# Prefetch point of the gate rows in the Strassen loop of the GLA-branch output projection

A Trainium2 kernel in Tile, reviewed for correctness before it was run.

## The reference

~~~python
import functools
import jax, jax.numpy as jnp
from jax import lax
import numpy as np
D_MODEL = 1024
BATCH = 1
SEQ = 1024
DEPTH = 1
DEC_BATCH = 1
DEC_SEQ = 32
PAST_LEN = 512
CHUNK = 64
H_A = 4
DK_A = 128
DV_A = 256
GATE_RANK = 16
GATE_TAU = 16.0
H_B = 8
HD_B = 64
BAND_CHUNKS = 8
REL_CLIP = 128
D_FF = 2816
CONV_W = 3
PLE_DIM = 256
EPS = 1e-6
QK_A = H_A * DK_A
V_A = H_A * DV_A
W_B = H_B * HD_B
REACH = BAND_CHUNKS * CHUNK
IN_SIZES = (QK_A, QK_A, V_A, V_A, GATE_RANK, W_B, W_B, W_B, D_MODEL, D_MODEL)
N_IN = sum(IN_SIZES)
kernel_name = 'hybrid_gla_chunkband_stream_step'
def rms_norm(x, g):
    xf = x.astype(jnp.float32)
    y = xf * lax.rsqrt(jnp.mean(xf * xf, axis=-1, keepdims=True) + EPS) * g.astype(jnp.float32)
    return y.astype(x.dtype)
def split_cols(z):
    idx = np.cumsum(IN_SIZES)[:-1].tolist()
    return jnp.split(z, idx, axis=-1)
def gla_branch(q, k, v, r, alr, w_a2, b_a2, g_gla, s0, block):
    B, T, _ = q.shape
    n = T // block
    f32 = jnp.float32
    log_a = jax.nn.log_sigmoid((alr @ w_a2 + b_a2).astype(f32)) / GATE_TAU
    def to_blocks(t, e):
        return t.astype(f32).reshape(B, n, block, H_A, e).transpose(1, 0, 3, 2, 4)
    qb = to_blocks(q, DK_A) * DK_A ** -0.5
    kb = to_blocks(k, DK_A)
    vb = to_blocks(v, DV_A)
    ab = to_blocks(log_a, DK_A)
    mask = jnp.tril(jnp.ones((block, block), dtype=bool))[:, :, None]
    def step(S, inp):
        qi, ki, vi, ai = inp
        b = jnp.cumsum(ai, axis=2)
        decay = jnp.exp(jnp.where(mask, b[:, :, :, None, :] - b[:, :, None, :, :], -jnp.inf))
        scores = jnp.einsum('bhic,bhjc,bhijc->bhij', qi, ki, decay)
        o = (jnp.einsum('bhij,bhjv->bhiv', scores, vi)
             + jnp.einsum('bhic,bhcv->bhiv', qi * jnp.exp(b), S))
        bl = b[:, :, -1]
        S = (jnp.exp(bl)[..., None] * S
             + jnp.einsum('bhjc,bhjv->bhcv', ki * jnp.exp(bl[:, :, None] - b), vi))
        return S, o
    s_fin, o = lax.scan(step, s0.astype(f32), (qb, kb, vb, ab))
    o = o.transpose(1, 0, 3, 2, 4).reshape(B, T, H_A, DV_A)
    o = o * lax.rsqrt(jnp.mean(o * o, axis=-1, keepdims=True) + EPS)
    o = o.reshape(B, T, V_A) * g_gla.astype(f32)
    o = o.astype(q.dtype) * jax.nn.silu(r)
    return o, s_fin.astype(s0.dtype)
def band_attend(q, k, v, q_pos, k_pos, rel_bias):
    s = jnp.einsum('bqhe,bkhe->bhqk', q, k).astype(jnp.float32) * HD_B ** -0.5
    rel = jnp.clip(q_pos[:, None] - k_pos[None, :], -REL_CLIP, REL_CLIP) + REL_CLIP
    bias = rel_bias.astype(jnp.float32)[:, rel]
    qc = q_pos // CHUNK
    kc = k_pos // CHUNK
    vis = ((k_pos[None, :] >= 0) & (kc[None, :] <= qc[:, None])
           & (kc[None, :] >= qc[:, None] - BAND_CHUNKS))
    s = jnp.where(vis, s + bias, -jnp.inf)
    p = jax.nn.softmax(s, axis=-1)
    return jnp.einsum('bhqk,bkhe->bqhe', p.astype(v.dtype), v)
def attn_prompt(q, k, v, rel_bias):
    B, T, _ = q.shape
    qh = q.reshape(B, T, H_B, HD_B)
    kh = k.reshape(B, T, H_B, HD_B)
    vh = v.reshape(B, T, H_B, HD_B)
    pad = ((0, 0), (REACH, 0), (0, 0), (0, 0))
    kp = jnp.pad(kh, pad)
    vp = jnp.pad(vh, pad)
    def one_chunk(c):
        start = c * CHUNK
        qc = lax.dynamic_slice_in_dim(qh, start, CHUNK, axis=1)
        kc = lax.dynamic_slice_in_dim(kp, start, REACH + CHUNK, axis=1)
        vc = lax.dynamic_slice_in_dim(vp, start, REACH + CHUNK, axis=1)
        q_pos = start + jnp.arange(CHUNK, dtype=jnp.int32)
        k_pos = start - REACH + jnp.arange(REACH + CHUNK, dtype=jnp.int32)
        return band_attend(qc, kc, vc, q_pos, k_pos, rel_bias)
    o = lax.map(one_chunk, jnp.arange(T // CHUNK, dtype=jnp.int32))
    o = o.transpose(1, 0, 2, 3, 4).reshape(B, T, W_B)
    keep = min(REACH, T)
    return o, kh[:, T - keep:], vh[:, T - keep:]
def attn_sample(q, k, v, rel_bias, cache_k, cache_v):
    B, T, _ = q.shape
    qh = q.reshape(B, T, H_B, HD_B)
    kh = k.reshape(B, T, H_B, HD_B)
    vh = v.reshape(B, T, H_B, HD_B)
    lc = cache_k.shape[1]
    k_all = jnp.concatenate([cache_k.astype(kh.dtype), kh], axis=1)
    v_all = jnp.concatenate([cache_v.astype(vh.dtype), vh], axis=1)
    k_pos = jnp.concatenate([PAST_LEN - lc + jnp.arange(lc, dtype=jnp.int32),
                             PAST_LEN + jnp.arange(T, dtype=jnp.int32)])
    q_pos = PAST_LEN + jnp.arange(T, dtype=jnp.int32)
    o = band_attend(qh, k_all, v_all, q_pos, k_pos, rel_bias)
    return o.reshape(B, T, W_B), kh, vh
def conv_ffn(h, conv_s0, w_up, conv_w, conv_b, w_down):
    T = h.shape[1]
    a, g = jnp.split(h @ w_up, [D_FF], axis=-1)
    gx = jnp.concatenate([conv_s0.astype(g.dtype), g], axis=1)
    gc = conv_b + sum(conv_w[i] * gx[:, i:i + T] for i in range(CONV_W))
    y = (jax.nn.gelu(gc) * a) @ w_down
    return y, gx[:, T:]
def layer_forward(x, pe, attn_fn, gla_s0, gla_block, conv_s0, w):
    (g_pre_mix, w_in, w_a2, b_a2, g_gla, rel_bias, w_br_a, w_br_b, w_out, g_post_mix,
     g_pre_ffn, w_up, conv_w, conv_b, w_down, g_post_ffn,
     g_pre_ple, w_ple_gate, w_ple, g_post_ple) = w
    h = rms_norm(x, g_pre_mix)
    qa, ka, va, ra, alr, qb, kb, vb, ga, gb = split_cols(h @ w_in)
    oa, s_gla = gla_branch(qa, ka, va, ra, alr, w_a2, b_a2, g_gla, gla_s0, gla_block)
    ob, k_rows, v_rows = attn_fn(qb, kb, vb, rel_bias)
    mix = (jax.nn.sigmoid(ga) * (oa @ w_br_a) + jax.nn.sigmoid(gb) * (ob @ w_br_b)) @ w_out
    x = x + rms_norm(mix, g_post_mix)
    f, conv_new = conv_ffn(rms_norm(x, g_pre_ffn), conv_s0, w_up, conv_w, conv_b, w_down)
    x = x + rms_norm(f, g_post_ffn)
    gate = jax.nn.sigmoid(rms_norm(x, g_pre_ple) @ w_ple_gate)
    x = x + rms_norm(gate * (pe @ w_ple), g_post_ple)
    return x, k_rows, v_rows, s_gla, conv_new
def setup_inputs(seed: int = 0) -> dict:
    key = jax.random.key(seed)
    ks = iter(jax.random.split(key, 32))
    nrm = lambda shape, scale: scale * jax.random.normal(next(ks), shape, jnp.float32)
    gain = lambda shape: 1.0 + nrm(shape, 0.01)
    lc = min(REACH, PAST_LEN)
    return {
        'x_prompt': nrm((BATCH, SEQ, D_MODEL), 1.0),
        'x_sample': nrm((DEC_BATCH, DEC_SEQ, D_MODEL), 1.0),
        'cache_attn_k': nrm((DEPTH, DEC_BATCH, lc, H_B, HD_B), 1.0),
        'cache_attn_v': nrm((DEPTH, DEC_BATCH, lc, H_B, HD_B), 1.0),
        'state_gla': nrm((DEPTH, DEC_BATCH, H_A, DK_A, DV_A), 1.0),
        'state_conv': nrm((DEPTH, DEC_BATCH, CONV_W - 1, D_FF), 1.0),
        'p_prompt': nrm((DEPTH, BATCH, SEQ, PLE_DIM), 1.0),
        'p_sample': nrm((DEPTH, DEC_BATCH, DEC_SEQ, PLE_DIM), 1.0),
        'g_pre_mix': gain((DEPTH, D_MODEL)),
        'w_in': nrm((DEPTH, D_MODEL, N_IN), D_MODEL ** -0.5),
        'w_a2': nrm((DEPTH, GATE_RANK, QK_A), GATE_RANK ** -0.5),
        'b_a2': nrm((DEPTH, QK_A), 0.1),
        'g_gla': gain((DEPTH, V_A)),
        'rel_bias': nrm((DEPTH, H_B, 2 * REL_CLIP + 1), 0.1),
        'w_br_a': nrm((DEPTH, V_A, D_MODEL), V_A ** -0.5),
        'w_br_b': nrm((DEPTH, W_B, D_MODEL), W_B ** -0.5),
        'w_out': nrm((DEPTH, D_MODEL, D_MODEL), D_MODEL ** -0.5),
        'g_post_mix': gain((DEPTH, D_MODEL)),
        'g_pre_ffn': gain((DEPTH, D_MODEL)),
        'w_up': nrm((DEPTH, D_MODEL, 2 * D_FF), D_MODEL ** -0.5),
        'conv_w': nrm((DEPTH, CONV_W, D_FF), CONV_W ** -0.5),
        'conv_b': nrm((DEPTH, D_FF), 0.02),
        'w_down': nrm((DEPTH, D_FF, D_MODEL), D_FF ** -0.5),
        'g_post_ffn': gain((DEPTH, D_MODEL)),
        'g_pre_ple': gain((DEPTH, D_MODEL)),
        'w_ple_gate': nrm((DEPTH, D_MODEL, D_MODEL), D_MODEL ** -0.5),
        'w_ple': nrm((DEPTH, PLE_DIM, D_MODEL), PLE_DIM ** -0.5),
        'g_post_ple': gain((DEPTH, D_MODEL)),
    }
def reference(x_prompt, x_sample, cache_attn_k, cache_attn_v, state_gla, state_conv,
              p_prompt, p_sample, g_pre_mix, w_in, w_a2, b_a2, g_gla, rel_bias,
              w_br_a, w_br_b, w_out, g_post_mix, g_pre_ffn, w_up, conv_w, conv_b,
              w_down, g_post_ffn, g_pre_ple, w_ple_gate, w_ple, g_post_ple):
    bp = x_prompt.shape[0]
    ts = x_sample.shape[1]
    yp, ys = x_prompt, x_sample
    kp_l, vp_l, sp_l, cp_l, ks_l, vs_l, ss_l, cs_l = [], [], [], [], [], [], [], []
    for l in range(DEPTH):
        w = (g_pre_mix[l], w_in[l], w_a2[l], b_a2[l], g_gla[l], rel_bias[l], w_br_a[l],
             w_br_b[l], w_out[l], g_post_mix[l], g_pre_ffn[l], w_up[l], conv_w[l],
             conv_b[l], w_down[l], g_post_ffn[l], g_pre_ple[l], w_ple_gate[l], w_ple[l],
             g_post_ple[l])
        yp, kp, vp, sp, cp = layer_forward(
            yp, p_prompt[l], attn_prompt,
            jnp.zeros((bp, H_A, DK_A, DV_A), jnp.float32), CHUNK,
            jnp.zeros((bp, CONV_W - 1, D_FF), yp.dtype), w)
        ys, ks, vs, ss, cs = layer_forward(
            ys, p_sample[l],
            functools.partial(attn_sample, cache_k=cache_attn_k[l], cache_v=cache_attn_v[l]),
            state_gla[l], ts, state_conv[l], w)
        kp_l.append(kp); vp_l.append(vp); sp_l.append(sp); cp_l.append(cp)
        ks_l.append(ks); vs_l.append(vs); ss_l.append(ss); cs_l.append(cs)
    return (yp, ys,
            jnp.stack(kp_l), jnp.stack(vp_l), jnp.stack(sp_l), jnp.stack(cp_l),
            jnp.stack(ks_l), jnp.stack(vs_l), jnp.stack(ss_l), jnp.stack(cs_l))
_drawn_inputs = setup_inputs
def setup_inputs(seed=0):
    import zlib
    import numpy as np
    out = dict(_drawn_inputs(seed))
    spreads = {}
    factors = {'g_pre_mix': 3.649,
     'g_gla': 36.903,
     'rel_bias': 19.592,
     'g_post_mix': 35.787,
     'g_pre_ffn': 32.343,
     'conv_b': 21.021,
     'g_post_ffn': 196.482,
     'g_pre_ple': 193.336,
     'g_post_ple': 200.0,
     'cache_attn_k': 8.0,
     'cache_attn_v': 8.0,
     'state_conv': 4.205}
    for name, (base, spread) in spreads.items():
        noise = np.random.default_rng([zlib.crc32(name.encode()), seed]).standard_normal(out[name].shape)
        drawn = base * np.exp(spread * noise) if base else spread * noise
        out[name] = __import__('jax').numpy.asarray(drawn.astype(out[name].dtype))
    for name, factor in factors.items():
        out[name] = (out[name] * factor).astype(out[name].dtype)
    return out
~~~

## The kernel before

This version deadlocked:

~~~text
DeadlockException: Deadlock detected!
Tile ev_1694_10669 (needed by I-10671, InstDMACopy from kernel.py::1564) is waiting for a slot of tag 'ev' of pool 'eb' (bufs=4); all of that tag's slots are held by ev_1687_10603, ev_1688_10604, ev_1689_10605, ev_1693_10668.
Tile raw_1708_10831 (needed by I-10832, InstDMACopy from kernel.py::1502) is waiting for a slot of tag 'raw' of pool 'wp' (bufs=2); all of that tag's slots are held by raw_1695_10672, raw_1703_10755.
If the tiles on a line above must be live at the same time, raise bufs= for their tag or give some of them another tag.
  line 2693, in kernel: with tile.TileContext(nc, schedule_with_timeline_sim=True) as tc:
~~~

Parts that the change does not touch are left out, as marked.

~~~python
import contextlib
import itertools
import numpy as np
import concourse.bass as bass
import concourse.bacc as bacc
import concourse.tile as tile
from concourse import mybir
from concourse.bass_utils import run_bass_kernel_spmd
from concourse.masks import make_identity
F32 = mybir.dt.float32
F32R = mybir.dt.float32r
U8 = mybir.dt.uint8
AF = mybir.ActivationFunctionType
ALU = mybir.AluOpType
P = 128
D = 1024
KT = 8
NP = 1024
NS = 32
T = NP + NS
CHUNKS = ((0, 352), (352, 704), (704, 1056))
NC = len(CHUNKS)
CW = max(b - a for a, b in CHUNKS)
DFF = 2816
FT = 22
EPS = 1e-6
TAU = 16.0
NEG = -3.0e38
G_PRE_MIX, G_GLA, G_POST_MIX, G_PRE_FFN, G_POST_FFN, G_PRE_PLE, G_POST_PLE = range(0, 56, 8)
B_A2, CONV_W, CONV_B = 56, 60, 126
N_VEC = 148
Q0, K0, V0, R0, QB0, KB0, VB0, GA0, GB0 = 0, 4, 8, 16, 24, 28, 32, 36, 44
MODE = 4
WARM = 8
LATE = 4
DVESQ = 1
MS = 1
EVB = 5
XB = 6
XFIRST = 0
PLE_DVE = (1,)
B_BUFS = 1
PS_BAND = (2, 4, 1)
BAND_GATES = (1, 1, 1, 0)
GLA_GATES = (0, 0, 1, 3)
GA_DENSE = 4
POOL_ADD = (0, 2, 4, 5, 6)
POOL_RES = (1, 5)
HP_D = 1
HP_G = 1
HP_O = 1
HP_Y = 1
POOL_SQN = (2, 3, 4, 5, 6)
POOL_SQG = ()
POOL_SQD = ()
POOL_SQO = ()
DVE_LO = (5,)
DVE_LO_O = (1, 3, 5, 7)
QSL = 2
KLL = 0
KLC = 0
NORM = 2
NORME = 0
KHC = 2
PSL = None
LOW_N = 50
LOW_G = 0
LOW_U = 0
LOW_K = 0
LOW_V = 0
SAMP = 0
NS_START = 0
NS_Z = ()
NS_N = (0, 2)
NS_GLA = 1
NS_LAST = 0
ALR3 = 1
NSE = 0
ORD = 'qkvv'
ORD0 = 'vvqk'
HPF = 1
SK = 1
U_BUFS = 12
LAST_STEPS = (1, 1, 1, 1, 1, 1, 1, 0)
ROWS = {19: ((1, 0),), 20: ((1, 1), (1, 2)), 21: ((1, 3), (1, 4)), 22: ((1, 5), (1, 6)), 23: ((1, 7), (1, 8)), 0: ((0, 9),), 1: ((0, 10),)}
ROWS0 = {0: ((0, 4), (0, 5)), 1: ((0, 6),), 2: ((0, 7), (0, 8)), 3: ((0, 9),), 4: ((0, 10),)}
AHEAD = (0, 1, 2, 3, 5, 6, 7, 9, 10, 11, 13, 14, 15, 17, 18, 19)
WS_ENG = (0, 0, 0, 0)
WL_ENG = (0, 0, 0, 0, 0, 0, 0)
Z_BUFS = 2
RES_BUFS = 4
OUT_STEPS = ((1, 1, 1, 2, 2, 2, 2, 1), (1, 1, 2, 2, 2, 1, 1, 1))
UP_STEPS = (1, 1, 1, 1, 0, 1, 0, 1) + (1,) * 12
# ... lines 94 to 97 left out
CVS = 0
SUM_ENG = 2
LO_ENG = 2
def emit(tc, a):
# ... lines 102 to 108 left out
    def pool(name, bufs=1, side="left"):
        return tc.alloc_tile_pool(name=name, bufs=bufs, side=side, reuse_waits="tile")
    def tl(p, shape, dt=F32, tag=None, bufs=None):
        tag = tag or nm("t")
        kw = {} if bufs is None else {"bufs": bufs}
        return p.tile(list(shape), dt, name=nm(tag), tag=tag, **kw)
    psum = tc.alloc_tile_pool(name="psum", bufs=1, space=bass.MemoryType.PSUM, reuse_waits="tile")
    banks = [6, 2, 0]
    dram = tc.alloc_tile_pool(name="dram", bufs=1, space=bass.MemoryType.DRAM)
# ... lines 118 to 121 left out
    def repsum(spec):
        nonlocal psum
        psum.release()
        psum = tc.alloc_tile_pool(name=nm("psum"), bufs=1, space=bass.MemoryType.PSUM, reuse_waits="tile")
# ... lines 126 to 232 left out
    HT, HC = T // 2, T // 4
    one, two = slice(0, HT), slice(HT, T)
    HK = KT // 2
# ... lines 236 to 367 left out
    S = {0: [lambda: p_split(1)], 2: [lambda: x_square(one, 0)], 3: [lambda: p_split(2), lambda: x_square(one, 1)],
# ... lines 369 to 374 left out
    PLE = [(n, c) for c in range(NC) for n in range(3)] + [(n, c) for n in range(3, KT) for c in range(NC)]
# ... lines 376 to 420 left out
    N = {(0, 0): [lambda: x_low(one, 3), alr_weights, lambda: x_square(two, 3)], (0, 2): [lambda: x_add(two, 2), lambda: first_split(3)],
# ... lines 422 to 491 left out
    XIN = {n: [lambda k, s, t=t, u=u, o=h.start: t[:, u.start + k, o + s.start : o + s.stop] for t in (xh, xl)]
# ... lines 493 to 500 left out
    def in_strassen(n1, n2, f, d1, d2, gain=None):
# ... lines 502 to 532 left out
        X = ps_pair()
        X_ = X[:, :, :HC]
# ... lines 535 to 542 left out
        Y = ps_pair()
        Y_ = Y[:, :, :HC]
        mul(Y, weight(s2), "t2", True, True)
        ve.tensor_tensor(c12, p1, Y_, op=ALU.add)
        Z = ps_pair()
        Z_ = Z[:, :, :HC]
        mul(Z, weight(s1), "t1", True, True)
        ve.tensor_tensor(q, p1, Z_, op=ALU.add)
        if not lead:
            mul(X, weight(a12), "b21", False, True)
            ac.activation(c11, X_, AF.Copy)
        s3 = plus(a11, a21, ALU.subtract)
        mul(Y, weight(s3), "t3", False, True)
        ve.tensor_tensor(c22, q, Y_, op=ALU.add)
        s4 = plus(a12, s2, ALU.subtract)
# ... lines 558 to 605 left out
    B, HA, X, R, S = {}, {}, {}, {}, {}
# ... lines 607 to 657 left out
    OB, GB = {}, {}
    FIRST = len(tiles) - 3
# ... lines 660 to 1003 left out
    WORK = [w for hp in range(4) for hd in range(2) for w in band_head(hp, hd)]
    NW = len(WORK) // 8
# ... lines 1006 to 1047 left out
    SEGS = [(0, 256), (256, 256), (512, 256), (768, 288)]
# ... lines 1049 to 1298 left out
    HD = FT // 2
# ... lines 1300 to 1302 left out
    WSUMS = ((quarter_of(1, 0), quarter_of(1, 1)), (d_ws[0], quarter_of(0, 0)), (quarter_of(0, 0), quarter_of(1, 0)), (d_ws[1], quarter_of(0, 1)))
# ... lines 1304 to 1461 left out
    output_copies(15)
    output_turns(15)
    results(15)
    while fill["at"] < len(units):
        if fill["at"] == len(units) - 1 and fill["now"] is None:
            split_tile()
        piece()
        flush()
    repsum((3, 1, 2))
    gp.release()
    gc.release()
    ev.release()
    ev = eb
    evb[0] = 4
    gb = {n: evt() for n in (4, 5, 6)}
    sx = pool("sx", side="right")
    op = pool("op", side="right")
    oa = {kt: [tl(op, [P, T], F32R, tag=f"oa{kt}{x}") for x in "hl"] for kt in (4, 5, 6, 7, 0, 1, 2, 3)}
    XO = {n: [[t[:, h] for t in oa[r + k]] for k in range(HK)] for n, r, h in (("b11", 0, one), ("b21", HK, one), ("b22", HK, two), ("t4", 0, two))}
    def raw_row(k):
        return oa[k][1].bitcast(F32)
    def split_both(n, k, t):
        split_hi_lo(*XO[n][k], t)
    wsp = {}
    def branch_half(key, t, eng=po):
        h, l = wsp[key] = [tl(wp, [P, HK, P], F32R, tag=x, bufs=4) for x in ("whi", "wlo")]
        ac.activation(h, t, AF.Copy)
        eng.tensor_tensor(l, t, h, op=ALU.subtract)
    raws, order_w = {}, []
    def weight_of(n, m):
        if n == "b":
            return a["w_br_b"][3, :, HK * (m % 2) : HK * (m % 2) + HK].rearrange("p k c -> p (k c)")
        if n[0] == "a":
            return branch_quarter(int(n[1]) - 1, int(n[2]) - 1, m)
        return d_wa[m, :, int(n[1])]
    def weights_load(i):
        if i < len(order_w) and order_w[i] not in raws:
            raw = tl(wp, [P, KT, P], tag="raw", bufs=2)
            for j, u in enumerate(order_w[i : i + 2]):
                raws[u] = raw[:, HK * j : HK * j + HK]
                dma.dma_start(raws[u].rearrange("p k c -> p (k c)"), weight_of(*u))
    for n in (4, 5, 6):
        dma.dma_start(gb[n], d_gb[n])
        if n == 4:
            for k in range(HK):
                dma.dma_start(raw_row(k), d_oa[k])
    for r in (two, one):
        for k in range(HK):
            dma.dma_start(raw_row(HK + k)[:, r], d_oa[HK + k, :, r])
    def branch_b(n, c):
        h, l = [t[n % 2] for t in FB] if n < 6 else wsp["b", n]
        s = chunk(c)
        ps = (BK[1 + c % 2][:, 0] if BK else ps_mm())[:, : s.stop - s.start]
        product(ps, [h], [l], [(k, k) for k in range(HK)], lambda k: OB["h"][:, k, s], lambda k: OB["l"][:, k, s])
        def evac():
            g = gb[n]
            ve.tensor_tensor(g[:, s], ps, g[:, s], op=ALU.mult)
            if n == KT - 1:
                ve.tensor_tensor(g[:, s], g[:, s], pairs_[HK - 1].g[1][:, s], op=ALU.add)
                split_hi_lo(mh[:, n, s], ml[:, n, s], g[:, s])
            elif c == NC - 1:
                dma.dma_start(d_tb[n], g)
        return evac
    sums = {}
    BK = None
    FB = fill["w"].pop(FIRST + 2)
    def first_sum(k):
        r = raw_row(k)
        sums[k] = tl(sx, [P, HT], tag="n", bufs=4)
        po.tensor_tensor(sums[k], r[:, one], r[:, two], op=ALU.subtract)
    def first_split(k):
        split_both("b11", k, raw_row(k)[:, one])
    def t1_split(k):
        split_both("t1", k, sums[k])
    def t2_split(k):
        ve.scalar_tensor_tensor(sums[k], sums[k], -1.0, raw_row(HK + k)[:, two], op0=ALU.mult, op1=ALU.subtract)
        split_both("t2", k, sums[k])
    thirds = {}
    def third_sum(k):
        t = thirds[k] = tl(sx, [P, HT], tag="t", bufs=1)
        po.tensor_tensor(t, raw_row(HK + k)[:, two], raw_row(k)[:, two], op=ALU.subtract)
    def b22_split(k):
        split_both("b22", k, raw_row(HK + k)[:, two])
    def t3_split(k):
        split_both("t3", k, thirds[k])
    def t4_sum(k):
        ve.scalar_tensor_tensor(sums[k], sums[k], -1.0, raw_row(HK + k)[:, one], op0=ALU.mult, op1=ALU.subtract)
    def b21_split(k):
        split_both("b21", k, raw_row(HK + k)[:, one])
    def t4_split(k):
        split_both("t4", k, sums[k])
    def half_tile():
        return tl(sx, [P, HT], tag="n", bufs=4)
    class Pair:
        pass
    pairs_ = {}
    def pair_load(m):
        q = pairs_[m] = Pair()
        q.m, q.x, q.v, q.w = m, BK[0 if m % 2 else 3], BK[2], BK[1]
        q.g = [evt() for i in range(2)]
        q.parts = [t[:, h] for t in (evt(), evt()) for h in (one, two)] if m == 0 else []
        for i in range(2):
            dma.dma_start(q.g[i], d_ga[m + HK * i])
    def pair_gate(m):
        q = pairs_[m]
        for i in range(2):
            if m + HK * i >= GA_DENSE:
                ac.activation(q.g[i], q.g[i], AF.Sigmoid)
    def gated_part(q, i, h, x, sign):
        o = v2(q.g[i][:, h])
        if sign < 0:
            ve.scalar_tensor_tensor(o, x, -1.0, o, op0=ALU.mult, op1=ALU.mult)
        else:
            ve.tensor_tensor(o, x, o, op=ALU.mult)
    def add_row(q, i):
        po.dma_start(d_tb[q.m + HK * i], q.g[i], accum_op=ALU.add)
    BRANCH = {"a11": ("b11", "x", True, False), "s0": ("t1", "v", True, False), "s1": ("t2", "x", False, False), "s3": ("b22", "v", False, True),
              "s2": ("t3", "x", False, False), "a12": ("b21", "w", True, True), "a22": ("t4", "x", False, True)}
    def branch_a(m, n):
        q = pairs_[m]
        b, to, first, last = BRANCH[n][0], getattr(q, BRANCH[n][1]), *BRANCH[n][2:]
        h, l = wsp.pop((n, m))
        for j in range(2):
            s = slice(j * HC, (j + 1) * HC)
            for k in range(HK):
                xh_, xl_ = [t[:, s] for t in XO[b][k]]
                o = to[:, j, :HC]
                pe.matmul(o, h[:, k], xh_, start=(first and k == 0), stop=False, skip_group_check=True)
                pe.matmul(o, h[:, k], xl_, start=False, stop=False, skip_group_check=True)
                pe.matmul(o, l[:, k], xh_, start=False, stop=(last and k == HK - 1), skip_group_check=True)
        X, V, W = [t[:, :, :HC] for t in (q.x, q.v, q.w)]
        def evac():
            if n in ("a11", "s0", "s1"):
                t = q.parts.pop(0) if q.parts else half_tile()
                setattr(q, n, t)
                ac.activation(v2(t), V if n == "s0" else X, AF.Copy)
            elif n == "s3":
                ve.tensor_tensor(v2(q.s1), V, v2(q.s1), op=ALU.add)
                gated_part(q, 0, two, v2(q.s1), 1)
            elif n == "s2":
                ve.tensor_tensor(v2(q.s0), X, v2(q.s0), op=ALU.add)
                gated_part(q, 1, two, v2(q.s0), -1)
            elif n == "a12":
                ve.tensor_tensor(v2(q.a11), W, v2(q.a11), op=ALU.add)
                gated_part(q, 0, one, v2(q.a11), 1)
                if m < HK - 1:
                    add_row(q, 0)
            else:
                gated_part(q, 1, one, X, -1)
                if m < HK - 1:
                    add_row(q, 1)
        return evac
    MIX = (0, 4, 1, 5, 2, 6, 3, 7)
    def mix_load(c):
        for k in MIX[:-2]:
            dma.dma_start(ml[:, k, chunk(c)].bitcast(F32), d_tb[k, :, chunk(c)])
    def mix_split(k, c):
        s = chunk(c)
        split_hi_lo(mh[:, k, s], ml[:, k, s], ml[:, k, s].bitcast(F32))
    def mix_last(c):
        s = chunk(c)
        g = pairs_[HK - 1].g[0][:, s]
        ve.tensor_tensor(g, g, tv[:, s], op=ALU.add)
        split_hi_lo(mh[:, HK - 1, s], ml[:, HK - 1, s], g)
    def terms():
        tr = pool("tr")
        for n in ("t1", "t2", "t3"):
            XO[n] = [[tl(tr, [P, HT], F32R, tag=f"{n}{k}{x}") for x in "hl"] for k in range(HK)]
        return tr
    NAMES = tuple(BRANCH)
    seq = [("b", n, c) for n in (4, 5, 6) for c in range(NC)] + [("a11", 0)]
    for m in range(HK):
        seq += [(n, m) for n in NAMES[1:6]] + [("a11", m + 1)] * (m + 1 < HK) + [("a22", m)]
    seq += [("b", KT - 1, c) for c in range(NC)]
    use = {("b", 6): 6, ("b", KT - 1): len(seq) - 3} | {u: i for i, u in enumerate(seq) if u[0] != "b"}
    order_w[:] = sorted(use, key=use.get)
    at = {}
    for u in order_w:
        at.setdefault(use[u] - 2, []).append(u)
    def split_weights(u):
        i = order_w.index(u)
        if i % 2 == 0:
            weights_load(i + 2)
        branch_half(u, raws.pop(u))
    weights_load(0)
    work = {0: [(first_sum, 0), (first_sum, 1), (first_split, 0)], 1: [(first_sum, 2), (first_split, 1)], 2: [(first_sum, 3), (first_split, 2)], 3: [(first_split, 3)],
            4: [(t1_split, 0)], 5: [(t1_split, 1), (t1_split, 2)], 6: [(t1_split, 3)], 7: [(t2_split, 0), (third_sum, 0)], 8: [(t2_split, 1)],
            9: [(t2_split, 2), (t2_split, 3)], 10: [(b22_split, 0), (b22_split, 1), (t3_split, 0), (third_sum, 1), (b22_split, 2), (b22_split, 3)],
            11: [(t3_split, 1), (third_sum, 2), (t3_split, 2), (third_sum, 3), (t3_split, 3)], 12: [(t4_sum, 0), (b21_split, 0), (t4_sum, 1), (b21_split, 1)],
            13: [(t4_sum, 2), (b21_split, 2), (t4_sum, 3), (b21_split, 3)], 14: [(t4_split, 0)], 15: [(t4_split, 1), (t4_split, 2), (t4_split, 3)]}
    tr = mp = None
    N = len(seq)
    for i, u in enumerate(seq):
        if i == 4:
            tr = terms()
        if i == 9:
            repsum((0, 0, 4))
            BK = [ps_pair() for x in range(4)]
            pair_load(0)
        evac = branch_b(*u[1:]) if u[0] == "b" else branch_a(u[1], u[0])
        if u[0] == "s0":
            if u[1] + 1 < HK:
                pair_load(u[1] + 1)
            else:
                gb[KT - 1], tv = evt(), evt()
                dma.dma_start(gb[KT - 1], d_gb[KT - 1])
                dma.dma_start(tv, d_tb[HK - 1])
        if u == ("a22", HK - 1):
            tr.release()
            op.release()
            mp = pool("mp")
            ml = tl(mp, [P, KT, T], F32R, tag="ml")
            mh = tl(mp, [P, KT, T], F32R, tag="mh")
            for c in range(NC):
                mix_load(c)
        for w in at.get(i, ()):
            split_weights(w)
        for f, x in work.get(i, ()):
            f(x)
        if u[0] == "s2":
            pair_gate(u[1])
        evac()
        if i >= N - 4:
            for k in ((0, 4), (1, 5), (2, 6), ())[i - N + 4]:
                mix_split(k, 0)
    for c in range(NC):
        mix_last(c)
    sx.release()
    ev.release()
    bo.release()
    repsum((3, 1, 2))
    d_x1 = tl(dram, [8, P, T], tag="d_x1")
    d_hn = tl(dram, [8, P, T], tag="d_hn")
    hh, hl = mh, ml
    zp = pool("zp")
    wo = pool("wo")
    def split_into(p, src, n, eng=ve):
        raw = tl(wp, [P, KT, P], tag="raw", bufs=2)
        dma.dma_start(raw, src)
        hi, lo = [], []
        for b in (slice(0, KT // 2), slice(KT // 2, KT)):
            hi.append(tl(p, [P, KT // 2, P], F32R, tag="ahi", bufs=n))
            lo.append(tl(p, [P, KT // 2, P], F32R, tag="alo", bufs=n))
            ac.activation(hi[-1], raw[:, b], AF.Copy)
            eng.tensor_tensor(lo[-1], raw[:, b], hi[-1], op=ALU.subtract)
        return hi, lo
    def pairs(t):
        return [t[:, k : k + 2] for k in range(0, KT, 2)]
    def newton(out, ps, tmp):
        y, t = [tl(tmp, [P, CW], tag=n, bufs=1) for n in ("y0", "y1")]
        ac.activation(y, ps, AF.Ln)
        ac.activation(y, y, AF.Exp, scale=-0.5)
        ve.tensor_tensor(t, y, y, op=ALU.mult)
        ve.scalar_tensor_tensor(t, t, -0.5, ps, op0=ALU.mult, op1=ALU.mult)
        ve.scalar_tensor_tensor(out, t, 1.5, y, op0=ALU.add, op1=ALU.mult)
    def squares(tmp, acc, i, src, later=False):
        if i == 0:
            ac.activation(acc, src, AF.Square)
            return None
        sq = tl(tmp, [P, 2, CW], tag="sq", bufs=2 if tmp is zp else 1)
        ac.activation(sq, src, AF.Square)
        def add():
            if i == 1:
                ve.scalar_tensor_tensor(acc, sq, 4 * EPS, acc, op0=ALU.add, op1=ALU.add)
            else:
                ve.tensor_tensor(acc, acc, sq, op=ALU.add)
        if later:
            return add
        add()
    def fold(acc):
        ve.tensor_tensor(acc[:, 0], acc[:, 0], acc[:, 1], op=ALU.add)
        return acc[:, 0]
    def norm_steps(tmp, c, z, acc, g, resid, keep, g_next, dst, spill=None, used=(CW,) * 4):
        s = chunk(c)
        def total(acc):
            fold(acc)
            h, l = tl(tmp, [P, CW], F32R, tag="y0", bufs=1), tl(tmp, [P, CW], F32R, tag="y1", bufs=1)
            ac.activation(h, acc[:, 0], AF.Copy)
            ve.tensor_tensor(l, acc[:, 0], h, op=ALU.subtract)
            return h, l
        def inverse(out, h, l):
            ps = ps_one()[:, :CW]
            pe.matmul(ps, ones["D"], h, start=True, stop=False)
            pe.matmul(ps, ones["D"], l, start=False, stop=True)
            newton(out, ps, tmp)
        def both(d, i):
            return d[2 * i : 2 * i + 2, :, s].rearrange("k p t -> p k t")
        zs = pairs(z)
        res = []
        nres = 4 if tmp is zp else 2
        def load(i):
            res.append(tl(tmp, [P, 2, CW], tag="res", bufs=nres))
            dma.dma_start(res[i], both(resid, i))
        def times(i, g, r):
            if g is None:
                ve.tensor_tensor(zs[i], zs[i], r.unsqueeze(1).to_broadcast([P, 2, CW]), op=ALU.mult)
                return
            for j in range(2):
                ve.scalar_tensor_tensor(zs[i][:, j], zs[i][:, j], col(g + 2 * i + j), r, op0=ALU.mult, op1=ALU.mult)
        for i in range(nres):
            load(i)
        hl_ = total(acc)
        yield
        rs = tl(tmp, [P, CW], tag="rs", bufs=1)
        inverse(rs, *hl_)
        yield
        acc2 = tl(tmp, [P, 2, CW], tag="accn", bufs=1)
        for i in range(KT // 2):
            if i:
                squares(tmp, acc2, i - 1, zs[i - 1])
            times(i, g, rs)
            ve.tensor_tensor(zs[i], zs[i], res[i], op=ALU.add)
            if len(res) < KT // 2:
                load(len(res))
            po.dma_start(both(keep, i), zs[i])
            yield
        squares(tmp, acc2, i, zs[i])
        yield
        hl_ = total(acc2)
        yield
        yield
        inverse(rstd(s), *hl_)
        yield
        def low_half(i):
            n = used[i]
            if n:
                nh, nl = dst(i)
                ve.tensor_tensor(nl[:, :, :n], zs[i][:, :, :n], nh[:, :, :n], op=ALU.subtract)
        for i in range(KT // 2):
            times(i, g_next, rstd(s))
            if spill is not None:
                po.dma_start(both(spill, i), zs[i])
            n = used[i]
            if n:
                ac.activation(dst(i)[0][:, :, :n], zs[i][:, :, :n], AF.Copy)
            if i:
                low_half(i - 1)
            yield
        low_half(i)
        yield
    wout = {}
    norm = None
    def norm_part(count):
        for i in range(count):
            next(norm, None)
    def out_weights(n):
        if n < KT:
            wout[n] = weights(a["w_out"][n], ve) if n < 2 else split_into(wo, a["w_out"][n], 12)
    upraw, wup = {}, {}
    def up_load(i):
        if i < len(AHEAD):
            if i % 5 < 2:
                upraw[i] = tl(wp, [P, KT, P], tag="raw", bufs=2)
            else:
                upraw[i] = tl(fp, [P, GW], tag="gx", bufs=3)[:, : KT * P].rearrange("p (k c) -> p k c", c=P)
            dma.dma_start(upraw[i], a["w_up"][AHEAD[i]])
    def up_split(i, p):
        if i < len(AHEAD):
            h, l = [tl(wp, [P, HK, P], F32R, tag=t, bufs=4) for t in ("whi", "wlo")]
            split_hi_lo(h, l, upraw[i][:, p * HK : p * HK + HK])
            wup[i, p] = h, l
    out_weights(0)
    out_weights(1)
    for c in range(NC):
        s = chunk(c)
        z = tl(zp, [P, KT, CW], tag="z", bufs=2)
        acc = tl(zp, [P, 2, CW], tag="accz", bufs=1)
        for n in range(KT):
            hi, lo = wout[n]
            ps = ps_mm()
            product(ps[:, :CW], hi, lo, [(k, k) for k in MIX], lambda k: mh[:, k, s], lambda k: ml[:, k, s])
            if c == 0:
                out_weights(n + 2)
                for k in MIX[2 * ((n - 1) % 3) : 2 * ((n - 1) % 3) + 2] if 0 < n < 7 else ():
                    mix_split(k, 1 + (n - 1) // 3)
            else:
                norm_part(OUT_STEPS[c - 1][n])
            if c == NC - 1 and n in (3, 4):
                up_load(n - 3)
            if c == NC - 1 and n in (4, 5):
                up_split(n - 4, 0)
                up_split(n - 4, 1)
            if n % 2 == 0:
                sq = acc if n == 0 else tl(zp, [P, 2, CW], tag="sq", bufs=2)
            ac.activation(sq[:, n % 2], ps[:, :CW], AF.Square)
            ac.activation(z[:, n], ps[:, :CW], AF.Copy, scale=col(G_POST_MIX + n))
            if n == 3:
                ve.scalar_tensor_tensor(acc, sq, 4 * EPS, acc, op0=ALU.add, op1=ALU.add)
            elif n % 2 and n > 1:
                ve.tensor_tensor(acc, acc, sq, op=ALU.add)
        if c == 0:
            log_exp()
        rest = norm
        norm = norm_steps(zp, c, z, acc, None, a["x"], d_x1, G_PRE_FFN,
                          lambda i, s=s: [t[:, 2 * i : 2 * i + 2, s] for t in (hh, hl)], d_hn,
                          (min(CW, max(0, HT - s.start)),) * 2 + (CW,) * 2)
        if c < NC - 1:
            next(norm)
            for i in rest or ():
                pass
        else:
# ... lines 1863 to 1866 left out
    GW = 2 + NP + 2 + NS
# ... lines 1868 to 1876 left out
    def activate_steps(f, gx, av):
        gc = tl(fp, [P, GW - 2], tag="gc", bufs=1)
        L = GW - 2
# ... lines 1880 to 1909 left out
    XS = {}
# ... lines 1911 to 2011 left out
    def up_strassen(f):
# ... lines 2013 to 2049 left out
        if not ahead:
            X = ps_pair()
            X_ = X[:, :, :HC]
# ... lines 2053 to 2056 left out
        if f == FT - 1:
            Y, Z = ps_pair(), ps_pair()
            Y_, Z_ = Y[:, :, :HC], Z[:, :, :HC]
# ... lines 2060 to 2062 left out
            mul(Z, weight(s4, WL_ENG[5]), "b22", True, True)
            s3 = plus(a11, a21, ALU.subtract, WS_ENG[2])
            ac.activation(c12, Z_, AF.Copy)
            mul(X, weight(a12, WL_ENG[3]), "b21", False, True)
            ac.activation(c11, X_, AF.Copy)
            V, U = ps_pair(), ps_pair()
            V_, U_ = V[:, :, :HC], U[:, :, :HC]
            W = ps_pair()
            W_ = W[:, :, :HC]
            mul(V, weight(s2, WL_ENG[1]), "t2", True, True)
            mul(W, weight(s3, WL_ENG[4]), "t3", True, True)
            mul(U, weight(s1, WL_ENG[2]), "t1", True, True)
            def ends():
# ... lines 2076 to 2085 left out
        Y = ps_pair()
        Y_ = Y[:, :, :HC]
# ... lines 2088 to 2091 left out
        Z = ps_pair()
        Z_ = Z[:, :, :HC]
        mul(Z, weight(s1, WL_ENG[2]), "t1", True, True)
        ve.tensor_tensor(q, p1, Z_, op=ALU.add)
        if not ahead:
            mul(X, weight(a12, WL_ENG[3]), "b21", False, True)
            ac.activation(c11, X_, AF.Copy)
        s3 = plus(a11, a21, ALU.subtract, WS_ENG[2])
        mul(Y, weight(s3, WL_ENG[4]), "t3", False, True)
        last_quarter(q, Y)
        s4 = plus(a12, s2, ALU.subtract, WS_ENG[3])
# ... lines 2103 to 2123 left out
    KS = (0, 4, 8, HD)
    RSRC = (0, 2, 4, 3, 5, 1, 6)
    WSRC = (quarter_of(0, 0), d_ws[1], d_ws[2], quarter_of(1, 1), quarter_of(0, 1), d_ws[0], d_ws[3])
    NU = 4 * len(RSRC)
# ... lines 2128 to 2192 left out
    X = {}
# ... lines 2194 to 2227 left out
    def spare_sums(ms, h, l):
        W = 132
# ... lines 2230 to 2296 left out
    E = {}
# ... lines 2298 to 2394 left out
    ROW_AT = {(0, 1): 0, (1, 1): 1, (2, 1): 2, (3, 1): 3, (3, 2): 4}
# ... lines 2396 to 2492 left out
    SETS = (one, slice(HT, HT + HC), slice(HT + HC, T))
# ... lines 2494 to 2546 left out
    LAST = {(1, 4): [(last_total, 0)], (1, 6): [(last_sum, 0), (last_inverse, 0)], (1, 7): [(last_rows, 0, 0)],
# ... lines 2548 to 2649 left out
def kernel(**inputs):
# ... lines 2651 to 2687 left out
    for n, v in arr.items():
        feed[f"in_{n}"] = v
        a[n] = nc.dram_tensor(f"in_{n}", v.shape, mybir.dt.from_np(v.dtype), kind="ExternalInput").ap()
    for n, s in outs.items():
        a[n] = nc.dram_tensor(f"out_{n}", s, F32, kind="ExternalOutput").ap()
# ... lines 2693 to 2709 left out
~~~

## The change

The loop over `seq` multiplies the branch projection in Strassen form, one row pair at a time. It prefetches the next pair's two gate rows into the four-slot `ev` tag, and for the last pair it prefetches `gb[KT - 1]` and `tv`. The change issues that prefetch in the `s3` step rather than the `s0` step. Pair 0, which also keeps its partial products in two `ev` tiles, then takes all its slots before pair 1 asks for any.

~~~diff
--- before.py
+++ after.py
@@ -1658,9 +1658,9 @@
             repsum((0, 0, 4))
             BK = [ps_pair() for x in range(4)]
             pair_load(0)
         evac = branch_b(*u[1:]) if u[0] == "b" else branch_a(u[1], u[0])
-        if u[0] == "s0":
+        if u[0] == "s3":
             if u[1] + 1 < HK:
                 pair_load(u[1] + 1)
             else:
                 gb[KT - 1], tv = evt(), evt()
~~~

## The check

The check is the build for the chip, then a run in the instruction-level simulator with its race detector on. The run must end, and the outputs must be finite and agree with the reference within bounds. The ways it can end:

A. it passes
B. a data race: two accesses to the same memory (SBUF, PSUM or DRAM) that nothing orders, a PSUM bank conflict among them
C. a semaphore race: a wait that different increments can meet, or an increment or clear that is not ordered with a wait and can change what the wait sees
D. deadlock or hang: instructions wait on each other for ever, whether the build finds the cycle, the simulator stops, or the run times out
E. NaN or inf turns up in an output or on the way
F. wrong values: finite, but they differ from the reference by more than the check allows
G. a read of memory that was never written or still holds another tile's data, or an access out of bounds
H. the build refuses the kernel: no space, an operand or instruction that the hardware rules do not allow, or a check of the builder such as low-precision accumulation
I. the chip stops the program with an error

## The review, before the run

**Why the earlier version stopped.** The tile numbers give pair 0 as ev_1687 and ev_1688 (the gates) and ev_1689 and ev_1690 (the two `q.parts` tiles). Pair 1's gates are 1693 and 1694. The second parts tile is first written by the `s1` evacuation at i=11, but `pair_load(1)` ran at i=10. First-write order was therefore g0, g1, P0, g0', g1', P1. Four slots went to 1687, 1688, 1689 and 1693. Tile 1694 waited, and P1 waited behind it. Without P1 the `s1` evacuation, and so `s2`, `s3` and the release of P0, g0 or g1, could not happen. This matches the report, which does not list 1690.

**`ev` slots after the change.** With `s3` at i=12, the order is g0, g1, P0, P1, g0', g1'.
- The first four follow `gb[4..6]`: one slot is spare, and the other three free when each `d_tb[n]` store ends (i=2, 5, 8).
- P1 holds only `q.s1` and is dead after the `s3` evacuation, so g0' takes its slot.
- P0 holds `q.a11` and `q.s0`. It is dead after `s2` (i=13) and `a12` (i=14), so g1' takes its slot, or takes g0's after `add_row(q, 0)`.
- Pair 1's gates are first needed at i=19 and i=20, well after that.
- Pair 2 loads at i=19, when the two pair 0 gate slots are free or draining through `add_row`. Pair 3 follows the same pattern.
- `gb[KT - 1]` and `tv` load at the last `s3`, beside g0 and g1 of pair 3, which makes exactly four. Both are read later, by `branch_b` of row 7 and by `mix_last`.

**Least trusted place: the loads around i=12 to 14.** `pair_load(1)` now precedes `weights_load(8)`, which brings the raw weights of `a22` of pair 0 and `s0` of pair 1. The g1' load cannot start until the `a12` evacuation.
- The weights of `a12` (0) and `a11` (1) are in the raw tile loaded at i=10, before the waiting DMA. `s2` uses the one loaded at i=8. So nothing that frees P0 needs a load issued behind g1'.
- If every engine kept strict code order there would be a cycle. The `a22` split stands ahead of `t4_split(0)` and of the `a12` evacuation in i=14, and it would wait for a raw load behind g1'.
- The scheduler may run other ready work. The raw load has a slot once the `s2` split is done. Running the raw load ahead of the waiting DMA breaks the cycle, but this is the residual risk.

**Other tags.**
- `raw` (2): tiles are loaded in pairs and released after both splits. The order among them is unchanged.
- `whi`/`wlo` (4): splits run two steps ahead, so at most about four are live.
- `n` (4): `sums[0..3]` are dead after `t4_split` (i=14, 15). The `a11` evacuation of pair 1 at i=15 comes after those calls in code. Later pairs hold at most three tiles plus the next `a11`.
- `t` (1): each `third_sum` follows the previous `t3_split`.

**Use before definition.** `pairs_[m + 1]` is read first by `branch_a(m + 1, "a11")`, which follows `a12` of pair m and therefore `s3`. `pair_gate` and `gated_part` come later still. Safe.

**PSUM.** `BK` assignments do not change. X alternates between `BK[0]` and `BK[3]`; V and W are shared and ordered by Tile's tracking of evacuation reads against the next matmuls.

**Uninitialised data.** The unused second half of P1 is never read. P0's two halves are each written by an activation before use.

**DRAM.** `d_ga`, `d_gb` and `d_tb` are read later than before. `d_tb[HK - 1]` gets no `add_row`, because of `m < HK - 1`, so loading `tv` later reads the same values.

**Numerics, shapes, space.** The arithmetic is untouched, the half views are [128, 528] as the `half_tile` ones are, and no allocation grows.

Chances: A 0.68, B 0.02, C 0.01, D 0.20, E 0.01, F 0.04, G 0.02, H 0.01, I 0.01.

Forecast: A

## The result

The version gave wrong values.

~~~text
output 0 (1, 1024, 1024): relative error 9.626e-01 (under 2e-2 is asked for); farthest at (0, 996, 619): -575.3619384765625 for 1319.7877197265625
output 1 (1, 32, 1024): relative error 1.027e+00 (under 2e-2 is asked for); farthest at (0, 29, 612): -467.69873046875 for 1112.7578125
output 2 (1, 1, 512, 8, 64): relative error 3.330e-07 (under 2e-2 is asked for); farthest at (0, 0, 213, 4, 54): -8.816641807556152 for -8.816650390625
output 3 (1, 1, 512, 8, 64): relative error 3.336e-07 (under 2e-2 is asked for); farthest at (0, 0, 161, 5, 15): 1.8367185592651367 for 1.8367096185684204
output 4 (1, 1, 4, 128, 256): relative error 2.580e-06 (under 2e-2 is asked for); farthest at (0, 0, 3, 3, 51): 207.1112060546875 for 207.11216735839844
output 5 (1, 1, 2, 2816): relative error 9.855e-01 (under 2e-2 is asked for); farthest at (0, 0, 1, 2191): 78.35285949707031 for -39.476097106933594
output 6 (1, 1, 32, 8, 64): relative error 4.343e-07 (under 2e-2 is asked for); farthest at (0, 0, 17, 4, 40): -9.065631866455078 for -9.065641403198242
output 7 (1, 1, 32, 8, 64): relative error 4.331e-07 (under 2e-2 is asked for); farthest at (0, 0, 22, 7, 7): -3.480520009994507 for -3.4805104732513428
output 8 (1, 1, 4, 128, 256): relative error 2.511e-06 (under 2e-2 is asked for); farthest at (0, 0, 2, 47, 130): -191.71212768554688 for -191.71322631835938
output 9 (1, 1, 2, 2816): relative error 9.477e-01 (under 2e-2 is asked for); farthest at (0, 0, 0, 1901): 11.012065887451172 for -101.07526397705078
~~~

## The repair

A later version passed the same check. Against the failing version:

~~~diff
--- before.py
+++ after.py
@@ -1467,19 +1467,19 @@
             split_tile()
         piece()
         flush()
     repsum((3, 1, 2))
     gp.release()
     gc.release()
     ev.release()
     ev = eb
     evb[0] = 4
-    gb = {n: evt() for n in (4, 5, 6)}
+    gb = {n: evt() for n in (4, 5)}
     sx = pool("sx", side="right")
     op = pool("op", side="right")
     oa = {kt: [tl(op, [P, T], F32R, tag=f"oa{kt}{x}") for x in "hl"] for kt in (4, 5, 6, 7, 0, 1, 2, 3)}
     XO = {n: [[t[:, h] for t in oa[r + k]] for k in range(HK)] for n, r, h in (("b11", 0, one), ("b21", HK, one), ("b22", HK, two), ("t4", 0, two))}
     def raw_row(k):
         return oa[k][1].bitcast(F32)
     def split_both(n, k, t):
         split_hi_lo(*XO[n][k], t)
     wsp = {}
@@ -1487,41 +1487,43 @@
         h, l = wsp[key] = [tl(wp, [P, HK, P], F32R, tag=x, bufs=4) for x in ("whi", "wlo")]
         ac.activation(h, t, AF.Copy)
         eng.tensor_tensor(l, t, h, op=ALU.subtract)
     raws, order_w = {}, []
     def weight_of(n, m):
         if n == "b":
             return a["w_br_b"][3, :, HK * (m % 2) : HK * (m % 2) + HK].rearrange("p k c -> p (k c)")
         if n[0] == "a":
             return branch_quarter(int(n[1]) - 1, int(n[2]) - 1, m)
-        return d_wa[m, :, int(n[1])]
+        return d_wa[m, :, ("s0", "s1", "s3", "s2").index(n)]
     def weights_load(i):
         if i < len(order_w) and order_w[i] not in raws:
             raw = tl(wp, [P, KT, P], tag="raw", bufs=2)
             for j, u in enumerate(order_w[i : i + 2]):
                 raws[u] = raw[:, HK * j : HK * j + HK]
                 dma.dma_start(raws[u].rearrange("p k c -> p (k c)"), weight_of(*u))
     for n in (4, 5, 6):
-        dma.dma_start(gb[n], d_gb[n])
+        dma.dma_start(gb[n] if n < 6 else oa[KT - 1][0].bitcast(F32), d_gb[n])
         if n == 4:
             for k in range(HK):
                 dma.dma_start(raw_row(k), d_oa[k])
     for r in (two, one):
         for k in range(HK):
             dma.dma_start(raw_row(HK + k)[:, r], d_oa[HK + k, :, r])
     def branch_b(n, c):
         h, l = [t[n % 2] for t in FB] if n < 6 else wsp["b", n]
         s = chunk(c)
         ps = (BK[1 + c % 2][:, 0] if BK else ps_mm())[:, : s.stop - s.start]
         product(ps, [h], [l], [(k, k) for k in range(HK)], lambda k: OB["h"][:, k, s], lambda k: OB["l"][:, k, s])
         def evac():
+            if n == 6 and c == 0:
+                gb[n] = evt()
             g = gb[n]
-            ve.tensor_tensor(g[:, s], ps, g[:, s], op=ALU.mult)
+            ve.tensor_tensor(g[:, s], ps, (oa[KT - 1][0].bitcast(F32) if n == 6 else g)[:, s], op=ALU.mult)
             if n == KT - 1:
                 ve.tensor_tensor(g[:, s], g[:, s], pairs_[HK - 1].g[1][:, s], op=ALU.add)
                 split_hi_lo(mh[:, n, s], ml[:, n, s], g[:, s])
             elif c == NC - 1:
                 dma.dma_start(d_tb[n], g)
         return evac
     sums = {}
     BK = None
     FB = fill["w"].pop(FIRST + 2)
@@ -1639,22 +1641,23 @@
     for u in order_w:
         at.setdefault(use[u] - 2, []).append(u)
     def split_weights(u):
         i = order_w.index(u)
         if i % 2 == 0:
             weights_load(i + 2)
         branch_half(u, raws.pop(u))
     weights_load(0)
     work = {0: [(first_sum, 0), (first_sum, 1), (first_split, 0)], 1: [(first_sum, 2), (first_split, 1)], 2: [(first_sum, 3), (first_split, 2)], 3: [(first_split, 3)],
-            4: [(t1_split, 0)], 5: [(t1_split, 1), (t1_split, 2)], 6: [(t1_split, 3)], 7: [(t2_split, 0), (third_sum, 0)], 8: [(t2_split, 1)],
-            9: [(t2_split, 2), (t2_split, 3)], 10: [(b22_split, 0), (b22_split, 1), (t3_split, 0), (third_sum, 1), (b22_split, 2), (b22_split, 3)],
-            11: [(t3_split, 1), (third_sum, 2), (t3_split, 2), (third_sum, 3), (t3_split, 3)], 12: [(t4_sum, 0), (b21_split, 0), (t4_sum, 1), (b21_split, 1)],
-            13: [(t4_sum, 2), (b21_split, 2), (t4_sum, 3), (b21_split, 3)], 14: [(t4_split, 0)], 15: [(t4_split, 1), (t4_split, 2), (t4_split, 3)]}
+            4: [(t1_split, 0)], 5: [(t1_split, 1), (t1_split, 2)], 6: [(t1_split, 3)], 7: [(third_sum, 0), (t2_split, 0)],
+            8: [(t2_split, 1), (t3_split, 0), (third_sum, 1)], 9: [(t2_split, 2), (t2_split, 3), (t3_split, 1), (third_sum, 2)],
+            10: [(b22_split, 0), (b22_split, 1), (t3_split, 2), (third_sum, 3), (b22_split, 2)],
+            11: [(b22_split, 3), (t3_split, 3), (t4_sum, 0), (b21_split, 0)], 12: [(t4_sum, 1), (b21_split, 1), (t4_sum, 2)],
+            13: [(b21_split, 2), (t4_sum, 3), (b21_split, 3)], 14: [(t4_split, 0), (t4_split, 1)], 15: [(t4_split, 2), (t4_split, 3)]}
     tr = mp = None
     N = len(seq)
     for i, u in enumerate(seq):
         if i == 4:
             tr = terms()
         if i == 9:
             repsum((0, 0, 4))
             BK = [ps_pair() for x in range(4)]
             pair_load(0)
~~~

## Which parts matter

Each of these was run through the same check:

- the repair without its part at lines 1476 to 1476 (from `gb = {n: evt() for n in (4, 5, 6)}`) of the failing version: passed the check
- only the part of the repair at lines 1504 to 1504 (from `dma.dma_start(gb[n], d_gb[n])`) of the failing version: read memory that it had not written, or went out of bounds ("RuntimeError: Attempt to read data for sbuf tensor ev_1618_10348 (id: 1029) accessed memory that's potentially conflicting with /   - ev_1580_10039 (line 114, ")
- only the part of the repair at lines 1517 to 1518 (from `g = gb[n]`) of the failing version: read memory that it had not written, or went out of bounds ("RuntimeError: Attempt to read data for sbuf tensor oa7h_1625_10361 (id: 1036) accessed memory that's potentially conflicting with /   - both_1455_9195 (line 114, ")
- only the part of the repair at lines 1648 to 1651 (from `4: [(t1_split, 0)], 5: [(t1_split, 1), (t1_split, 2)], 6: [(t1_split, `) of the failing version: gave wrong values ("output 0 (1, 1024, 1024): relative error 9.903e-01 (under 2e-2 is asked for); farthest at (0, 802, 349): 1026.013427734375 for -747.0116577148438 / output 1 (1, 32, 1024): relative error 1.081e+00 (under 2e-2 is asked for); farthest at (0, 26, 599): -359.2677917480469 for 1193.3660888671875 / output 2 (1, 1, 512, 8, 64): relative error 3.330e-07 (under 2e-2 is asked for); farthest at (0, 0, 213, 4, 54): -8.816641807556152 for -8.816650390625")
- the repair without its part at lines 1496 to 1496 (from `return d_wa[m, :, int(n[1])]`) of the failing version: gave wrong values ("output 0 (1, 1024, 1024): relative error 9.903e-01 (under 2e-2 is asked for); farthest at (0, 802, 349): 1026.013427734375 for -747.0116577148438 / output 1 (1, 32, 1024): relative error 1.081e+00 (under 2e-2 is asked for); farthest at (0, 26, 599): -359.2677917480469 for 1193.3660888671875 / output 2 (1, 1, 512, 8, 64): relative error 3.330e-07 (under 2e-2 is asked for); farthest at (0, 0, 213, 4, 54): -8.816641807556152 for -8.816650390625")
- only the part of the repair at lines 1496 to 1496 (from `return d_wa[m, :, int(n[1])]`) of the failing version: gave wrong values, as before

## Why

Two faults share this result, and both are older than the changed line. The version before stopped with a build deadlock, so its numbers were never compared. Moving the prefetch from `s0` to `s3` let the program run to its end and exposed them. The outputs fit: K and V rows and GLA states (2, 3, 4, 6, 7, 8) agree to 3e-6 or better. Everything downstream of the branch projection (0, 1, 5, 9) is off by about 1.

**First fault: the `work` table reads raw rows after they are overwritten.** `raw_row(k)` is `oa[k][1]`, the low tile, so splitting a row in place replaces its raw values with low parts. `third_sum(k)` subtracts `raw_row(k)[:, two]` from `raw_row(HK + k)[:, two]`, and must therefore precede `b22_split(k)`, which rewrites `raw_row(HK + k)[:, two]`.

- `third_sum(0)` stands at step 7, before the splits, and is right.
- Step 10 lists `(b22_split, 1)` and only later `(third_sum, 1)`.
- `third_sum(2)` and `third_sum(3)` stand at step 11, after `(b22_split, 2)` and `(b22_split, 3)` at step 10.

So three of the four tiles hold lo(b22) − b12 instead of b22 − b12. They become `t3`, which `s2` multiplies into X for every pair. X then feeds both halves of row `m + HK`, through the `s2` and `a22` evacuations. Tile keeps these conflicting accesses in code order, so this is no race, and the bytes were written, so nothing objects.

**Second fault: `return d_wa[m, :, int(n[1])]`.** The repair takes the slot from `("s0", "s1", "s3", "s2")`. By that order slot 2 holds `s3` and slot 3 holds `s2`. The failing line exchanges them, so `s3` (times `b22`) and `s2` (times `t3`) each use the other's weights. The code that writes `d_wa` is left out, so its layout is inferred from the repair and the runs.

**The repair.** The new line 1496 cures the second fault. The new table at 1648 to 1651 cures the first: `third_sum` 1 and 2 move to steps 8 and 9, ahead of every `b22_split`, and `third_sum(3)` at step 10 precedes `(b22_split, 3)`, now at step 11. Each `t3_split` still comes before the next `third_sum`, as the single `t` slot needs.

Either alone is not enough. The repair without 1496 gave wrong values, the table alone gave wrong values, and 1496 alone gave wrong values.

The lines at 1476, 1504 and 1517 to 1518 load the gate row of `n == 6` into `oa[KT - 1][0]`, where all three of its evacuations read it, and take its `ev` tile at the first of them. The repair without 1476 passed. Lines 1504 and 1517 to 1518 depend on each other: each alone reads a tile that nothing has filled. They do not bear on this fault. "The table alone" and "the repair without 1496" differ only by these parts, and every printed digit of their errors agrees.

The table plus line 1496 should therefore suffice; that pair was not run. Also not run are the repair without the table and the repair without the two gate-row parts together. How much of the error each fault contributes is not settled.

## On a chip

Yes: the overwritten operand and the exchanged weight slots lie in the program's own order and addressing, so a chip would compute the same kind of wrong numbers and report no error. This rests on the code and the simulator's comparison; no chip run is shown.

## The review in hindsight

The review forecast A, with 0.04 on F. The step that failed is "The arithmetic is untouched". That holds for the diff, but the version before had died at build, so nothing showed its arithmetic to be right. The review treated untouched lines as proven lines.

It came close at "`t` (1): each `third_sum` follows the previous `t3_split`." That checks who holds the slot and not what `third_sum` reads. Setting `third_sum`'s operand `raw_row(HK + k)[:, two]` beside `b22_split`, which splits that same region in place, and reading step 10 of `work` from left to right would have shown `(b22_split, 1)` before `(third_sum, 1)`.

The exchange in `weight_of` could not be confirmed by reading, because the writer of `d_wa` is left out. Still, an index taken from a digit in a name, with its producer out of sight, deserved a line among the doubts.

The slot count for `ev` held up: the deadlock is gone, and the loads around i=12 to 14 did not produce another.

## What to carry to other kernels

When a change removes a deadlock, the code behind it may never have produced a number, so review its values as new code and not only the diff. Where a tile is split or overwritten in place, list every reader of the old contents and check that each stands before the overwrite in code order. Tile orders the accesses faithfully even when that order is wrong, and neither a race report nor a check for unwritten memory will show it. When two repairs each still fail alone, look for two independent faults.
